# A change to a kernel

A Trainium2 kernel in raw Bass. Each change is traced through the code before it is run; then its result is given, and at the end why.

## The inputs

From the reference program:

~~~python
D_MODEL = 1024
BATCH = 1
SEQ = 1024
DEPTH = 2
DEC_BATCH = 8
DEC_SEQ = 4
PAST_LEN = 1024
PAGE_SIZE = 128
HEAD_DIM = 128
N_MEM = 256
ML_HEADS = 4
ML_W = ML_HEADS * HEAD_DIM
ML_CHUNK = 128
GM_GROUPS = 4
GM_GW = 128
GM_W = GM_GROUPS * GM_GW
GM_CHUNK = 128
AT_HEADS = 8
AT_KV_HEADS = 2
AT_W = AT_HEADS * HEAD_DIM
KV_W = AT_KV_HEADS * HEAD_DIM
IDX_HEADS = 8
IDX_DIM = 64
TOPK_MAX = 256
Q_BLOCK = 128
XA_HEADS = 4
XA_W = XA_HEADS * HEAD_DIM
ROPE_THETA = 500000.0
ROPE_FRAC = 4
NORM_EPS = 1e-6
N_EVEN = (DEPTH + 1) // 2
N_ODD = DEPTH // 2
EVEN_SPLITS = (ML_W, ML_W, ML_W, ML_W, ML_HEADS, ML_HEADS, ML_W,
               GM_W, GM_W, GM_W,
               XA_W, XA_W)
ODD_SPLITS = (AT_W, KV_W, KV_W, AT_W,
              IDX_HEADS * IDX_DIM, IDX_HEADS, IDX_DIM,
              XA_W, XA_W)
EVEN_IN = sum(EVEN_SPLITS)
ODD_IN = sum(ODD_SPLITS)
EVEN_OUT = ML_W + GM_W + XA_W
ODD_OUT = AT_W + XA_W
kernel_name = 'hybrid_mlstm_gmlp_dsa_decoder_step'
~~~

The reference program's inputs, by name, type and shape:

~~~text
x_prompt: float32 [1, 1024, 1024]
x_sample: float32 [8, 4, 1024]
state_mlstm_C: float32 [1, 8, 4, 128, 128]
state_mlstm_n: float32 [1, 8, 4, 128]
state_mlstm_m: float32 [1, 8, 4]
cache_attn_k: float32 [1, 80, 128, 2, 128]
cache_attn_v: float32 [1, 80, 128, 2, 128]
cache_idx_k: float32 [1, 80, 128, 64]
cache_mem_k: float32 [2, 8, 256, 4, 128]
cache_mem_v: float32 [2, 8, 256, 4, 128]
page_table: int32 [8, 8]
mem_prompt: float32 [1, 256, 1024]
norm_even: float32 [1, 1024]
w_in_even: float32 [1, 1024, 5128]
b_if_even: float32 [1, 8]
mlstm_hnorm: float32 [1, 512]
gmlp_ln_g: float32 [1, 512]
gmlp_ln_b: float32 [1, 512]
gmlp_w: float32 [1, 4, 128, 128]
gmlp_b: float32 [1, 4, 128]
w_out_even: float32 [1, 1536, 1024]
norm_odd: float32 [1, 1024]
w_in_odd: float32 [1, 1024, 4168]
attn_qn: float32 [1, 128]
attn_kn: float32 [1, 128]
w_out_odd: float32 [1, 1536, 1024]
w_mem_kv: float32 [2, 1024, 1024]
mem_qn: float32 [2, 128]
mem_kn: float32 [2, 128]
~~~

## The kernel

This version passes the check below. Parts that the changes do not touch are left out, as marked.

~~~python
import concourse.bass as bass
from concourse import mybir
from contextlib import ExitStack
import numpy as np
F32 = mybir.dt.float32
F32R = mybir.dt.float32r
ALU = mybir.AluOpType
ACT = mybir.ActivationFunctionType
AX = mybir.AxisListType
P = 128
D = 1024
KC = D // P
SEQ = 1024
NB, NT = 8, 4
SMP = NB * NT
TOK = SEQ + SMP
TILES = SEQ // P
HD = 128
NH = 4
MEM = 256
MC = MEM // P
QH, KVH = 8, 2
IH, ID = 8, 64
# ... lines 24 to 30 left out
CW = 512
OUT_CHUNKS = 12
EARLY = 4
# ... lines 34 to 37 left out
class Stage:
# ... lines 39 to 44 left out
    def sb(self, name, shape, dt=F32):
        return self.ctx.enter_context(self.nc.sbuf_tensor(f"{self.name}_{name}", shape, dt))
    def ps(self, name, cols=512):
        return self.ctx.enter_context(self.nc.psum_tensor(f"{self.name}_{name}", [P, cols], F32))
    def sem(self, name, n=None):
        if n is not None:
            return [self.sem(f"{name}{i}") for i in range(n)]
        sem = self.ctx.enter_context(self.nc.semaphore(f"{self.name}_{name}"))
        self.nums.append(sem.num)
        return sem
# ... lines 55 to 67 left out
        for lo, hi in runs:
            self.nc.all_engine_barrier(sems_to_clear=range(lo, hi))
    def block(self, last=False):
# ... lines 71 to 74 left out
        self.eng, self.sem, self.base, self.n, self.per = eng, sem, 0, 0, 0
# ... lines 76 to 81 left out
def split(dve, link, x, hi, lo):
    link(dve.tensor_copy(hi, x))
    return dve.tensor_tensor(lo, x, hi, ALU.subtract)
def products(pe, out, terms):
    last = len(terms) - 1
    for k, ((xh, xl), (wh, wl)) in enumerate(terms):
        pe.matmul(out, xh, wh, start=(k == 0), stop=False)
        pe.matmul(out, xh, wl, start=False, stop=False)
        ins = pe.matmul(out, xl, wh, start=False, stop=(k == last))
# ... lines 91 to 100 left out
def other_constants(G, c, link):
# ... lines 102 to 129 left out
    select(G, link, c.head_row[:, :, :], [[1, NH], [0, P]], 0, -1, ALU.is_equal, 0.0)
# ... lines 131 to 136 left out
def bc(ap, axis, n):
    ap = ap.unsqueeze(axis)
    return ap.broadcast_to([n if i == axis else x for i, x in enumerate(ap.shape)])
def heads(ap, n=NH):
    return ap.rearrange("p (h d) -> p h d", h=n)
EARLY_SLICES = (4, 5, 6)
RAW_LOADS_EVEN = 20
def early_w(c, k):
    return c.scratch[:, D * (k + 1):D * (k + 2)]
# ... lines 146 to 158 stand in the diff
        yl = [s.sb(f"yT_lo{u}", [P, YC, P], F32R) for u in range(2)]
        xb = [s.sb(f"x{u}", [P, D]) for u in range(2)]
        x = lambda t: c.scratch[:, D * t:D * t + D] if t < 2 else xb[t % 2][0:rows_in(t), :]
# ... lines 162 to 174 stand in the diff
        def _(sp):
            def load_y(t):
                if t >= 3:
                    sp.wait_ge(tr, t - 2)
                sp.dma_start(yb[t % 2][0:rows_in(t), :], c.y_even[cols_in(t), :]).then_inc(y_in[t % 2], 16)
            def load_x(t):
                if t >= 4:
                    sp.wait_ge(stored[t % 2], 16 * (t // 2 - 1))
# ... lines 183 to 196 stand in the diff
                load_y(t)
                load_x(t)
        @block.gpsimd
        def _(pool):
            G = nc.gpsimd
# ... lines 202 to 213 stand in the diff
                v = c.ssq[:, t:t + 1]
                pool.wait_ge(sqd, t + 1)
# ... lines 216 to 219 left out
        def _(pe):
            T = nc.tensor
# ... lines 222 to 255 stand in the diff
            product(0, range(3, 4), split=True)
            product(1, range(4))
            for k in range(4, YC):
                product(0, range(k, k + 1), split=True)
                product(1, range(k, k + 1))
                if k == 8:
                    turned(2)
# ... lines 263 to 269 stand in the diff
                    T.transpose(c.banks[:, D * t + P * k:D * t + P * k + P], x(t)[:, P * k:P * k + P], c.ident[:, :])
            sample()
        @block.scalar
        def _(act):
            A = nc.scalar.activation
            def upper(t, parts=range(3)):
                u, rows = t % 2, rows_in(t)
                for j in parts:
                    if j == 0 and t:
                        act.wait_ge(tr, t)
                    if j == 0 and t >= 2:
                        act.wait_ge(mm, t - 1)
# ... lines 282 to 299 stand in the diff
                w_upper(k)
# ... lines 301 to 307 stand in the diff
                A(junk, x(t), ACT.Square, accum_out=c.ssq[:, t:t + 1]).then_inc(sqd, 1)
            for t in range(2, TILES):
                upper(t + 1)
                store(t)
            store(L)
            act.wait_ge(stored[0], 16 * 3)
            act.wait_ge(stored[1], 16 * 2)
        @block.vector
        def _(dve):
            V = nc.vector
            link = Link(dve, dch)
# ... lines 319 to 336 stand in the diff
                V.tensor_tensor(x(t), psO[t % 2][:, :], x(t), ALU.add).then_inc(add, 1)
            def scale(t):
# ... lines 339 to 347 stand in the diff
                w_lower(k)
            lower(2)
# ... lines 350 to 352 left out
            for t in range(2, TILES):
                lower(t + 1)
# ... lines 355 to 358 left out
            for j, e in enumerate(halves):
                dve.wait_ge(mm, T1 + j)
                link(V.tensor_tensor(x(L)[:, e], psO[0][SMP:2 * SMP, e], x(L)[:, e], ALU.add))
                V.tensor_tensor(x(L)[:, e], psO[0][0:SMP, e], x(L)[:, e], ALU.add).then_inc(add, 1)
FIRST_ODD = 3
def index_memory(c, L):
# ... lines 365 to 368 left out
    c.ids_in = L.pool_sem("table_in")
# ... lines 370 to 386 left out
def idle():
    while True:
        yield
def front0_plan():
# ... lines 391 to 403 left out
    for s in range(37, 53):
        plan[s].append("cached")
    for s in range(53, 62):
        plan[s].append("state")
    for s in range(61, 79):
        plan[s].append("chunk")
    for s in range(79, 92):
        plan[s].append("mlp")
    return plan
def layer0_front(nc, c, a, o):
    T1, L = TILES + 1, TILES
    COPY, SILU, SIGM = range(3)
# ... lines 416 to 422 stand in the diff
    cols_in = lambda t: slice(P * t, P * t + rows_in(t))
    V1 = HD + 1
# ... lines 425 to 431 stand in the diff
        gates = s.sb("gates", [P, TOK])
        S, X = s.sb("scratch", [P, 7232]), c.scratch
        BF = mybir.dt.bfloat16
        x = [S[:, D * u:D * u + D] for u in range(2)]
# ... lines 436 to 439 left out
        wm = [X[:, 2048 + 512 * r:2560 + 512 * r] for r in range(WM)]
# ... lines 441 to 465 left out
        before, fade = s.sb("m_before", [NH, 16]), s.sb("fade", [NH, 16])
# ... lines 467 to 488 left out
        gw, gwT = (S[:, at:at + 512].rearrange("p (g t) -> p g t", g=NH) for at in (3072, 6672))
        lg, lb = S[:, 5648:6160], S[:, 6160:6672]
# ... lines 491 to 501 stand in the diff
        sqd, rsd, xn, xt, xe, pch, dch = (s.sem(n) for n in ("ssq", "rstd_made", "xn", "transposed", "xT_split",
                                                             "pool_chain", "dve_chain"))
        mem_in, kg_in, wm_in, kst = s.sem("mem_in"), s.sem("key_gammas_and_w_if_in"), s.sem("w_mem_in", WM), s.sem("keys_stored")
# ... lines 505 to 520 left out
        vones, ltr, lqe, lke, lsc, zz, zex, ptd, lmm, vwd, nd, up, cd, gt, hd_, hsd, ssd, hrs, lyd = (s.sem(n) for n in (
# ... lines 522 to 529 left out
        cleared, gwt, gwr, gva, grs, gcen, gvd, gmx, gyd = (s.sem(n) for n in (
# ... lines 531 to 536 left out
        def part(n):
            return sum(kind(i) != COPY for i in range(0, n + 1, T1))
        def evacuated(n):
            of = sum(by_dve(i) == by_dve(n) for i in range(n + 1))
            return (ev_v, of) if by_dve(n) else (ev_a, of)
# ... lines 542 to 568 left out
        def _(sp):
# ... lines 570 to 807 left out
            def load_gu(i):
                t = tile_at(i)
                last = late_gate(i)
# ... lines 811 to 814 left out
                sp.wait_ge(*stored_by(unit_of(E_U if last else E_GB, t)))
                sp.dma_start(u_of(i)[0:rows_in(t), :], c.h_even[cols_in(t), E_U:E_U + CW]).then_inc(gu_in[2 if last else i % 2], 16)
                if not last:
                    sp.dma_start(gg[i % 2][0:rows_in(t), :], c.h_even[cols_in(t), E_GB:E_GB + CW]).then_inc(gu_in[i % 2], 16)
            def store_m(i):
                t = tile_at(i)
                sp.wait_ge(gyd, T1 - 1 if i == T1 - 3 else i + 1)
                done = gst[i % 2] if i < T1 - 1 else c.y_last
                sp.dma_start(c.y_even[cols_in(t), CW:2 * CW], u_of(i)[0:rows_in(t), :]).then_inc(done, 16)
            def loads_mlp():
# ... lines 825 to 838 left out
                for i in range(T1 + 1):
# ... lines 840 to 848 left out
                    if i == 5:
# ... lines 850 to 853 left out
                        sp.dma_start(y0, c.y_even[cols_in(0), :]).then_inc(y0_in, 16)
                    yield
            def dense(n):
# ... lines 857 to 859 left out
                at, t = ORDER[chunk][0], TILE[j]
                sp.wait_ge(*evacuated(n))
# ... lines 862 to 868 stand in the diff
            sp.wait_ge(mystored[0], 16 * 5)
            sp.wait_ge(C0_st[0], 32)
# ... lines 871 to 875 left out
        def _(pool):
            G = nc.gpsimd
            link = Link(pool, pch)
            def load_w(n):
                if n >= RAW:
                    pool.wait_ge(split_d, n - RAW + 1)
                chunk, kk = divmod(n, KC)
                pool.dma_start(raw[n % RAW][:, :], a["w_even"][ORDER[chunk][0] // CW, :, CW * kk:CW * kk + CW]).then_inc(w_in[n % RAW], 16)
# ... lines 884 to 892 left out
            made = Link(pool, c.made)
# ... lines 894 to 979 left out
            def state():
                pool.wait_ge(vmix, NB)
                G.memset(v[1][:, :, HD:V1], 1.0).then_inc(vones, 1)
                for _ in range(7):
                    yield
                gates_of(0)
                yield
                yield
            def chunk():
                for i in range(T1):
                    if i:
                        gates_of(i)
                    squares_of(i)
                    yield
                    rstd_of(i)
                    yield
            def mlp():
# ... lines 997 to 1017 left out
            follow(plan, UNITS, dense, norm=rstds(), keys=keys(), gates=idle(), rows=idle(), mem=squares_mem(), turn=idle(),
                   cached=squares_cached(), state=state(), chunk=chunk(), mlp=mlp())
        @block.tensor
        def _(pe):
# ... lines 1022 to 1165 left out
            def cacheds():
# ... lines 1167 to 1226 left out
            def state():
# ... lines 1228 to 1307 left out
            def chunk():
                turned_qk(1)
                yield
                chunk_scores(1)
                yield
                for i in range(1, T1):
                    chunk_mix(i)
                    if i + 1 < T1:
                        turned_qk(i + 1)
                    yield
                    chunk_update(i)
                    if i + 1 < T1:
                        chunk_scores(i + 1)
                    yield
            def mlp():
# ... lines 1323 to 1331 left out
                def mixed(i):
# ... lines 1333 to 1340 left out
                    ins.then_inc(gmx, 1)
                for i in range(T1 - 1):
                    mixed(i)
                    if i == T1 - 2:
# ... lines 1345 to 1347 left out
                        for j in range(OUT_CHUNKS):
                            T.transpose(c.banks[:, P * j:P * j + P], y0[:, P * j:P * j + P], c.ident[:, :])
# ... lines 1350 to 1353 left out
            follow(plan, UNITS, dense, norm=norms(), keys=keys(), gates=gate_rows(), rows=idle(), mem=mems(), turn=turn(),
                   cached=cacheds(), state=state(), chunk=chunk(), mlp=mlp())
        @block.scalar
# ... lines 1357 to 1362 stand in the diff
                    act.wait_ge(*stored_by(n - ST))
                if in_parts(n):
                    ins = A(st[n % ST][0:SMP, :], psD[n % 2][SMP:2 * SMP, :], ACT.Copy)
                    if kind(n) == COPY:
                        ins.then_inc(tanhs, 1)
                        return
                    ins.then_inc(parts, 1)
                    act.wait_ge(whole, part(n))
                if by_dve(n):
                    A(st[n % ST][0:rows, :], psD[n % 2][0:rows, :], ACT.Tanh).then_inc(tanhs, 1)
                else:
                    A(st[n % ST][0:rows, :], psD[n % 2][0:rows, :], ACT.Copy).then_inc(ev_a, 1)
# ... lines 1375 to 1382 left out
            def w_upper(n):
                act.wait_ge(w_in[n % RAW], 16 * (n // RAW + 1))
                A(wh[:, n, :], raw[n % RAW][:, :], ACT.Copy).then_inc(upper, 1)
            def x_upper(j):
                act.wait_ge(xt, j + 1)
                for h in range(2):
                    rows = rows_in(TILE[j])
                    A(xh[:, 4 * h:4 * h + 4, cols_in(TILE[j])], heads(psB[:, 512 * h:512 * h + 512])[:, :, 0:rows], ACT.Copy).then_inc(upper, 1)
# ... lines 1391 to 1489 left out
            def cacheds():
                front(TILES)
                yield
                for n in range(NB):
                    act.wait_ge(ktr, 2 * n + 1)
                    if n == 0:
                        act.wait_ge(od, TILES)
                    A(ckT[:, :, 0:P], heads(psC[:, 0:512]), ACT.Copy, scale=qn2[:, 0:1]).then_inc(kca, 1)
                    yield
                exps(TILES)
                for _ in range(7):
                    yield
            def state():
                act.wait_ge(ltr, 1)
                A(sqT, psB[:, 0:P], ACT.Copy).then_inc(lqe, 1)
                yield
                act.wait_ge(zz, 1)
                A(sZ, sZ, ACT.Exp).then_inc(zex, 1)
                yield
                for _ in range(5):
                    yield
                act.wait_ge(it2, NH)
                A(sT, psB[:, 512:512 + P], ACT.Copy).then_inc(itc, 1)
                yield
                act.wait_ge(it3, 1)
                for h in range(NH):
                    ins = A(num[0:SMP, h, 0:HD], psB[0:SMP, P * h:P * h + P], ACT.Copy, scale=col(L, W_, h))
                ins.then_inc(ind, 1)
                yield
# ... lines 1519 to 1534 left out
            def chunk():
                queries_of(1)
                yield
                exps_of(1)
                yield
                for i in range(1, T1):
                    inter_of(i)
                    if i + 1 < T1:
                        queries_of(i + 1)
                    yield
# ... lines 1545 to 1552 stand in the diff
            link = Link(dve, dch)
            def slice_w(n):
                chunk, r, from_ = n // KC, n % RING, raw[n % RAW]
                dve.wait_ge(w_in[n % RAW], 16 * (n // RAW + 1))
                if n >= RING:
                    was, kk = divmod(n - RING, KC)
                    if kk < KC // 2:
                        dve.wait_ge(freed, KC // 2 * was + kk + 1)
                    else:
                        dve.wait_ge(mm, T1 * (was + 1))
                if ORDER[chunk][1] != COPY:
                    link(V.tensor_scalar(wh[:, r, :], from_[:, :], 0.5, None, ALU.mult))
                    V.scalar_tensor_tensor(wl[:, r, :], from_[:, :], 0.5, wh[:, r, :], ALU.mult, ALU.subtract).then_inc(split_d, 1)
# ... lines 1566 to 1571 stand in the diff
                    acc = psD[n % 2][0:SMP, :]
                    dve.wait_ge(parts, part(n))
                    V.tensor_tensor(acc, acc, st[n % ST][0:SMP, :], ALU.add).then_inc(whole, 1)
                if chunk + 1 < len(ORDER):
# ... lines 1576 to 1581 left out
                if by_dve(n):
                    dve.wait_ge(tanhs, evacuated(n)[1])
                    y = st[n % ST][0:rows, :]
                    if kind(n) == COPY:
                        V.tensor_tensor(y, y, psD[n % 2][0:SMP, :], ALU.add).then_inc(ev_v, 1)
                    elif kind(n) == SILU:
                        V.scalar_tensor_tensor(y, y, 1.0, psD[n % 2][0:rows, :], ALU.add, ALU.mult).then_inc(ev_v, 1)
                    else:
                        V.tensor_scalar(y, y, 1.0, 0.5, ALU.add, ALU.mult).then_inc(ev_v, 1)
            def norms():
# ... lines 1592 to 1596 left out
                def w_lower(n):
                    dve.wait_ge(upper, n + 1 + 2 * (n >= RAW))
                    V.tensor_tensor(wl[:, n, :], raw[n % RAW][:, :], wh[:, n, :], ALU.subtract).then_inc(split_d, 1)
                def x_lower(j):
                    t = TILE[j]
                    for h in range(2):
                        k4, from_ = slice(4 * h, 4 * h + 4), heads(psB[:, 512 * h:512 * h + 512])[:, :, 0:rows_in(t)]
                        dve.wait_ge(upper, RAW + 1 + h if j == 0 else KC + 3 + h)
# ... lines 1605 to 1773 left out
            def cacheds():
                sums(TILES)
                dve.wait_ge(qe, T1)
                dve.wait_ge(ystored[1], 16 * 4)
                dve.wait_ge(qt, TILES)
                for g in range(NH):
                    ins = V.tensor_tensor(qTm[:, g, :, :], bc(qTs[:, g, :], 1, NB), c.seq_cols[:, :, :], ALU.mult)
                ins.then_inc(masked, 1)
                yield
                for n in range(NB):
                    dve.wait_ge(ktr, 2 * n + 2)
                    if n == 0:
                        dve.wait_ge(od, TILES)
                    V.tensor_scalar(ckT[:, :, P:2 * P], heads(psC[:, 512:1024]), qn2[:, 0:1], None, ALU.mult).then_inc(kcd, 1)
                    if n == 1:
                        each_rstd()
                    yield
                maxima(TILES)
                dve.wait_ge(ex, T1)
                V.reciprocal(rows_tot[:, :], rows_tot[:, :]).then_inc(rcp, 1)
                dve.wait_ge(rcp, T1)
                V.tensor_scalar(pr[:, 0:MEM], pr[:, 0:MEM], rows_tot[:, :], None, ALU.mult).then_inc(pn, 1)
                yield
                dve.wait_ge(pt, T1)
                for j in range(MC):
                    V.tensor_tensor(pTm[j], bc(heads(psC[:, P * j:P * j + P]), 2, NB), bc(c.seq_cols[:, :, :], 1, NH), ALU.mult).then_inc(pm, 1)
                for _ in range(5):
                    yield
                gated_rows()
                yield
# ... lines 1804 to 1842 left out
            def state():
# ... lines 1844 to 1923 left out
            def chunk():
                keys_of(1)
                yield
                V.memset(C, 0.0).then_inc(cd, 1)
                exponents(1)
                mean_squares(0)
                weights(1)
                yield
                for i in range(1, T1):
                    y_of(i - 1)
                    values(i)
                    total(i)
                    h_of(i)
                    if i + 1 < T1:
                        keys_of(i + 1)
                    yield
                    if i + 1 < T1:
                        exponents(i + 1)
                    mean_squares(i)
                    state_of(i)
                    if i + 1 < T1:
                        weights(i + 1)
                    yield
            def norm(i):
# ... lines 1948 to 1952 left out
                V.tensor_scalar(y[0:rows, :], y[0:rows, :], mv[u][0:rows, 0:1], mv[u][0:rows, 1:2],
                                ALU.subtract, ALU.mult).then_inc(gcen, 1)
            def mixed(i):
                u, rows = i % 2, rows_in(TILE[i])
                dve.wait_ge(gmx, i + 1)
# ... lines 1958 to 1963 left out
            def gated(i):
                u, rows = i % 2, rows_in(TILE[i])
                gate = st[(UNITS - T1 + i) % ST] if late_gate(i) else gg[u]
                V.tensor_tensor(u_of(i)[0:rows, :], u_of(i)[0:rows, :], gate[0:rows, :], ALU.mult).then_inc(gyd, 1)
            def mlp():
# ... lines 1969 to 1973 left out
                V.tensor_tensor(gwT, heads(psA[:, 0:512]), bc(c.causal[:, :], 1, NH), ALU.mult).then_inc(gwr, 1)
                dve.wait_ge(ws_in, 40 * 16)
                V.tensor_tensor(ws[:, :, :], ws[:, :, :], bc(c.causal[0:SMP, 0:SMP], 1, NH), ALU.mult).then_inc(gwr, 1)
                norm(1)
                yield
                for i in range(T1):
                    if i == T1 - 2:
                        mixed(T1 - 2)
                        dve.wait_ge(*evacuated(UNITS - 2))
                        gated(T1 - 2)
                        mixed(T1 - 1)
                    if 0 < i < T1 - 1:
                        mixed(i - 1)
                        gated(i - 1)
# ... lines 1988 to 1995 stand in the diff
def front_plan():
    UNITS = 8 * (TILES + 1)
# ... lines 1998 to 2024 left out
def layer1_front(nc, c, a, o):
    T1, B, FIRST, K, N = TILES + 1, TILES, TOPK // P, TOPK, PAST + NT
    ORDER = ((3, False), (4, False), (7, True), (0, False), (1, False), (2, False), (5, True), (6, True))
    WK, RING, RAW, ST, PAGED = IH + ID, 12, 4, 3, 3
    UNITS = len(ORDER) * T1
# ... lines 2030 to 2042 left out
    cols_in = lambda t: slice(P * t, P * t + rows_in(t))
    plan, amid = front_plan()
    with Stage(nc, "front") as s:
        xh, xl = s.sb("xT_hi", [P, KC, TOK + SMP], F32R), s.sb("xT_lo", [P, KC, TOK], F32R)
        wh, wl = (s.sb(n, [P, RING, CW], F32R) for n in ("w_hi", "w_lo"))
        raw = c.raw
        st = [s.sb(f"st{r}", [P, CW]) for r in range(ST)]
# ... lines 2050 to 2097 left out
        psD = [s.ps(f"acc{u}") for u in range(2)]
# ... lines 2099 to 2101 left out
        split_d, freed, mm, ev_a, ev_v, tanhs, stored = (
            s.sem("weights_split"), s.sem("slices_free"), s.sem("products"), s.sem("evacuated_by_act"),
            s.sem("evacuated_by_dve"), s.sem("tanhs"), s.sem("stored", ST))
# ... lines 2105 to 2125 left out
        xhi, whi = s.sem("first_xT_upper"), s.sem("first_weights_upper")
# ... lines 2127 to 2140 left out
        def part(n):
            return sum(ORDER[m // T1][1] for m in range(2 * T1 - 2, n + 1, T1))
        def evacuated(n):
            of = sum(by_dve(m) == by_dve(n) for m in range(n + 1))
            return (ev_v, of) if by_dve(n) else (ev_a, of)
# ... lines 2146 to 2306 left out
        def _(pool):
            G = nc.gpsimd
            link, link2 = Link(pool, pch), Link(pool, pch2)
            def load_w(q):
                if q >= RAW:
                    pool.wait_ge(split_d, q - RAW + 1)
                chunk, k = divmod(q, KC)
                pool.dma_start(raw[q % RAW][:, :], a["w_odd"][ORDER[chunk][0], :, CW * k:CW * k + CW]).then_inc(c.raw_in[q % RAW], 16)
# ... lines 2315 to 2329 left out
            def rstds():
# ... lines 2331 to 2334 left out
                for t in range(2, T1):
# ... lines 2336 to 2339 left out
                    link(G.tensor_tensor(v, v, c.eps[0:rows, 0:1], ALU.add))
                    G.tensor_tensor(r, v, c.half[0:rows, 0:1], ALU.pow).then_inc(rsd, 1)
# ... lines 2342 to 2347 stand in the diff
                    pool.wait_ge(wkd, t + 1)
                    pool.wait_ge(rope_in, 32)
# ... lines 2350 to 2437 left out
            follow(plan, UNITS, dense, amid, norm=rstds(), prep=rotates(), smp=doubles(), index=blocks(), find=idle(), mem=squares_mem(),
                   cached=squares_cached(), qk=heads_ready(), copy=idle(), cached_copy=idle(), decide=idle())
        @block.tensor
        def _(pe):
            T = nc.tensor
            def half(n, side):
# ... lines 2444 to 2461 left out
                for k in range(KC // 2 * side, KC // 2 * side + KC // 2):
# ... lines 2463 to 2471 left out
                    else:
                        T.matmul(out[0:rows, :], xh[:, k, to], wh[:, r, :], start=(k == 0), stop=False, skip_group_check=True)
                        T.matmul(out[0:rows, :], xh[:, k, to], wl[:, r, :], start=False, stop=False, skip_group_check=True)
                        ins = T.matmul(out[0:rows, :], xl[:, k, to], wh[:, r, :], start=False, stop=(k == KC - 1),
                                       skip_group_check=True)
# ... lines 2477 to 2612 left out
            def cacheds():
# ... lines 2614 to 2672 left out
        def _(act):
# ... lines 2674 to 2722 left out
            def w_upper(q):
                from_, there = slice_in(q)
                act.wait_ge(*there)
                A(wh[:, q, :], from_, ACT.Copy).then_inc(whi, 1)
# ... lines 2727 to 2857 left out
            def cacheds():
                front(TILES)
                yield
                act.wait_ge(qn_in, 16)
                for b in range(NB):
                    act.wait_ge(ktr, 2 * b + 1)
                    if b == 0:
                        act.wait_ge(od, TILES)
                    A(ckT[:, :, 0:P], heads(psC[:, 0:512]), ACT.Copy, scale=qn[:, 0:1]).then_inc(kca, 1)
                    yield
                for _ in range(7):
                    yield
# ... lines 2870 to 2973 left out
                def w_lower(q):
                    dve.wait_ge(whi, q + 1 + (q >= KC // 2))
                    V.tensor_tensor(wl[:, q, :], slice_in(q)[0], wh[:, q, :], ALU.subtract).then_inc(split_d, 1)
# ... lines 2977 to 3311 left out
def layer1_back(nc, c, a, o):
    T1, L, B = TILES + 1, TILES, TILES
    SC = HD ** -0.5
    QK, H10, N = (QH + KVH) * HD, QH + KVH, PAST + NT
    JOBS, UNITS, KRING, TRING, RAW = QH * B, 16, 4, 6, 4
# ... lines 3317 to 3320 left out
    cols_in = lambda t: slice(P * t, P * t + rows_in(t))
    block_of = lambda g: g // QH
    width = lambda g: (block_of(g) + 1) * P
    halves = lambda g: [(k, min(512, width(g) - k)) for k in range(0, width(g), 512)]
# ... lines 3325 to 3331 left out
    with Stage(nc, "back") as s:
        with Stage(nc, "back_first") as first:
            G = first.sb("smp", [P, 2 * OUT_CHUNKS * D])
            F = first.sb("scratch", [P, 7168])
        wh, wl = (s.sb(n, [P, OUT_CHUNKS, D], F32R) for n in ("w_hi", "w_lo"))
# ... lines 3337 to 3369 left out
        yh, yl = ([t[:, at:at + 1536].rearrange("p (k q) -> p k q", q=P) for t in yt] for at in (0, 1536))
        psS, psX = s.ps("s", 1024), s.ps("x", 1024)
        psT, psO = c.banks[:, 0:1024], c.banks[:, 1024:2048]
# ... lines 3373 to 3379 left out
        made, vst, outs = s.sem("made"), s.sem("v_stored"), s.sem("outs")
        g_in, stored = s.sem("gate_in", 2), s.sem("y_stored", 2)
# ... lines 3382 to 3389 left out
        y_in, x_in, ytr, yhi, ylo, mm, add, fin = (s.sem("y_in", 2), s.sem("x_in", 2), s.sem("y_transposed"), s.sem("upper"), s.sem("lower"),
                                                   s.sem("products"), s.sem("sums_added"), s.sem("out_stored", 2))
# ... lines 3392 to 3529 left out
            def load_x(j):
                t, u = TILE[j], j % 2
                if j >= 2:
                    sp.wait_ge(fin[u], 16 * (j // 2))
                sp.dma_start(x[u][0:rows_in(t), :], x_rows(t)).then_inc(x_in[u], 16)
# ... lines 3535 to 3642 left out
        def _(pe):
# ... lines 3644 to 3670 left out
            def smp_scores(m):
# ... lines 3672 to 3676 left out
                for n in range(KVH):
                    for q in range(4):
                        u, e = 4 * m + q, slice(32 * q, 32 * q + 32)
                        ins = T.matmul(bankY[e, :], qz[:, n, seq_of(u), e], skT[u % TRING][:, n, :], start=(n == 0), stop=(n == 1),
                                       skip_group_check=True)
# ... lines 3682 to 3792 left out
            def product(j):
                rows, u = rows_in(TILE[j]), j % 2
                acc = (psS, psO)[u]
# ... lines 3796 to 3802 left out
                for k in range(0 if j == T1 - 1 else OUT_CHUNKS):
                    for e in HALVES:
                        if j == 0:
                            T.matmul(acc[0:2 * SMP, e], yh[0][:, k, 0:2 * SMP], wh[:, k, e], start=(k == 0), stop=False, skip_group_check=True)
                            ins = T.matmul(acc[0:2 * SMP, e], yh[0][:, k, 0:2 * SMP], wl[:, k, e], start=False, stop=(k == OUT_CHUNKS - 1),
                                           skip_group_check=True)
# ... lines 3809 to 3811 left out
                        ins = T.matmul(acc[0:rows, e], yl[u][:, k, 0:rows], wh[:, k, e], start=False, stop=(k == OUT_CHUNKS - 1),
                                       skip_group_check=True)
# ... lines 3814 to 3833 left out
        def _(act):
# ... lines 3835 to 3925 left out
            def upper(j):
                u, rows = j % 2, rows_in(TILE[j])
                if j >= 2:
                    act.wait_ge(mm, j - 1)
                for m, bank in enumerate((psT[:, 0:512], bankX, bankY)):
                    act.wait_ge(ytr, 3 * j + m + 1)
                    A(yh[u][:, 4 * m:4 * m + 4, 0:rows], heads(bank)[:, :, 0:rows], ACT.Copy).then_inc(yhi, 1)
# ... lines 3933 to 3942 left out
        def _(dve):
            V = nc.vector
            link = Link(dve, dch)
            def preps():
                for todo in STEPS:
                    for p, step in todo:
# ... lines 3949 to 3957 left out
                        if step == 2:
                            dve.wait_ge(rsd, 1)
                            link(V.tensor_tensor(y, y, bc(ssq[u][0:rows, :], 2, HD), ALU.mult))
                            for lo, hi, j, n in ((0, QH * HD, 0, QH), (QH * HD, QK, 1, KVH)):
                                part = heads(qk[u][0:rows, lo:hi], n)
# ... lines 3963 to 4073 left out
            def lower(j):
                u, rows = j % 2, rows_in(TILE[j])
                for m, bank in enumerate((psT[:, 0:512], bankX, bankY)):
                    dve.wait_ge(yhi, 3 * j + m + 1)
                    to = yl[u][:, 4 * m:4 * m + 4, 0:rows] if j else yh[0][:, 4 * m:4 * m + 4, SMP:2 * SMP]
                    V.tensor_tensor(to, heads(bank)[:, :, 0:rows], yh[u][:, 4 * m:4 * m + 4, 0:rows], ALU.subtract).then_inc(ylo, 1)
# ... lines 4080 to 4107 left out
def decoder(nc, a, o, stop=99):
    c = Names()
    with Stage(nc, "all") as st, nc.allow_non_contiguous_dma(reason="columns of a few hundred elements"):
# ... lines 4111 to 4123 left out
        keysT1, vals1 = st.sb("mem_keysT1", [P, NH, MEM]), st.sb("mem_vals1", [P, MC, NH * HD])
# ... lines 4125 to 4127 left out
        c.y_even = nc.dram_tensor("y_even", [TOK, 1536], F32).ap()
        c.y_odd = nc.dram_tensor("y_odd", [TOK, 1536], F32).ap()
        c.bias_rows = nc.dram_tensor("bias_rows", [SMP, 8, PAST + NT], F32).ap()
        c.x1 = nc.dram_tensor("x1", [TOK, D], F32).ap()
        X = st
        c.scratch = X.sb("scratch", [P, 5120])
        c.raw = [X.sb(f"w{u}", [P, CW])[:, :] for u in range(4)]
        c.ssq, c.rstd = X.sb("ssq", [P, 2]), X.sb("rstd", [P, 2])
        c.lowest, c.over = X.sb("lowest", [P, 7]), X.sb("over", [P, 7])
        S, H = c.scratch, QH + KVH
# ... lines 4138 to 4141 left out
        c.qk_ssq = [S[:, 5024 + H * u:5024 + H * u + H] for u in range(2)]
        c.key_page = lambda r, p: c.raw[2 * r + p // 2][:, 256 * (p % 2):256 * (p % 2) + 256]
        c.banks = X.ps("banks", 2048)
# ... lines 4145 to 4161 stand in the diff
            layer1_front(nc, c, a, o)
            if stop < 8: return
            layer1_back(nc, c, a, o)
def laid_out(inputs):
    f = {n: np.ascontiguousarray(v) for n, v in inputs.items()}
    def chunks(w, columns):
        k = w.reshape(KC, P, -1).transpose(1, 0, 2)
        return np.ascontiguousarray(np.stack([k[:, :, q:q + CW] for q in columns]).reshape(len(columns), P, KC * CW))
# ... lines 4170 to 4206 left out
~~~

## The check

Each version is built for the chip and then run in the instruction-level simulator with its race detector on. The run must end, and the outputs must be finite and agree with the reference within bounds. A version can fail by a data race, a semaphore race, a deadlock, NaN or inf, wrong values, a read of memory that it has not written, or a refusal by the build. The simulator fills memory that was never written with NaN and refuses most reads of bytes that still belong to an earlier tile.

## Change 1, to the kernel above

~~~diff
--- before.py
+++ after.py
@@ -146,13 +146,21 @@
 def early_slice(c, q):
     at = 3584 + CW * (q - EARLY_SLICES[0])
     return c.scratch[:, at:at + CW]
+def next_w(c, part, k):
+    ring = c.ring[part]
+    at = 2 * k - 2 if k else NEXT_SLOT
+    return ring[:, at:at + 2, :].rearrange("p r n -> p (r n)")
+def next_y(c, part, j):
+    return heads(c.ring[part][:, NEXT_SLOT + 2 + j, :])
+RING_EVEN, NEXT_SLOT, IN_RING = 12, 8, 5
 def out_project(nc, c, a):
     T1, L, YC, LATE = TILES + 1, TILES, OUT_CHUNKS, 4
     rows_in = lambda t: P if t < TILES else SMP
     cols_in = lambda t: slice(P * t, P * t + rows_in(t))
     halves = (slice(0, 512), slice(512, 1024))
     with Stage(nc, "out0") as s:
-        wh, wl = (s.sb(n, [P, YC, D], F32R) for n in ("w_hi", "w_lo"))
+        rest = [s.sb(n, [P, YC - IN_RING, D], F32R) for n in ("w_hi", "w_lo")]
+        last = s.sb("last_gate", [P, CW])
         late = [s.sb(f"w{u}", [P, D]) for u in range(LATE)]
         yb = [s.sb(f"y{u}", [P, YC * P]) for u in range(2)]
         yh = [s.sb(f"yT_hi{u}", [P, YC, P], F32R) for u in range(2)]
@@ -162,13 +170,20 @@
         gam, junk = c.scratch[:, 2048:3072], c.scratch[:, 3072:3584].bitcast(mybir.dt.bfloat16)
         w = lambda k: early_w(c, k) if k < EARLY else late[k % LATE][:, :]
         psT = c.banks[:, 0:512 * 3]
-        psO = [s.ps(f"acc{u}", D) for u in range(2)]
+        psO = [s.ps("acc0", D), c.acc]
+        last_acc, last_y = psO[1][:, 512:1024], c.scratch[:, 512:1024]
         late_in = s.pool_sem("w_in", LATE)
         y_in, x_in, first_in, kept, stored = (s.sem(n, 2) for n in ("y_in", "x_in", "first_x_in", "first_x_stored", "x_stored"))
         tr, hi, lo, mm, add = (s.sem(n) for n in ("transposed", "upper", "lower", "products", "sums"))
         whi, pieces, gam_in, sqd, rsd, xn = (s.sem(n) for n in ("w_upper", "w_split", "gamma_in", "squares", "rstd_made", "x_normed"))
         pch, dch = s.sem("pool_chain"), s.sem("dve_chain")
+        ltd, lgd, lyd = s.sem("last_tanh"), s.sem("last_gate_made"), s.sem("last_y")
         block = s.block()
+        def w_part(part, k):
+            return next_w(c, part, k) if k < IN_RING else rest[part][:, k - IN_RING, :]
+        wh, wl = (lambda k: w_part(0, k)), (lambda k: w_part(1, k))
+        def y_part(part, t, k):
+            return next_y(c, part, k // 4)[:, k % 4, :] if t == 0 and k < 8 else (yh, yl)[part][t % 2][:, k, :]
         def w_there(k):
             return (c.early_in[k // 2], 32) if k < EARLY else (late_in[k % LATE], 16 * (k // LATE))
         @block.sync
@@ -183,14 +198,15 @@
                 src = a["x_sample"].rearrange("b t d -> (b t) d") if t == L else a["x_prompt"][0, cols_in(t), :]
                 sp.dma_start(x(t), src).then_inc((first_in if t < 2 else x_in)[t % 2], 16)
             load_y(1)
-            sp.wait_ge(c.y_last, 16)
-            load_x(0)
+            load_x(1)
+            sp.wait_ge(lyd, 1)
+            sp.dma_start(c.y_even[cols_in(TILES - 1), CW:2 * CW], last_y).then_inc(c.y_last, 16)
             load_y(2)
             load_x(2)
             load_x(3)
-            sp.wait_ge(pieces, 2)
-            load_x(1)
-            sp.wait_ge(pieces, 3)
+            sp.wait_ge(c.y_last, 16)
+            load_x(0)
+            sp.wait_ge(pieces, 1)
             sp.dma_start(gam, a["norm_odd"].to_broadcast([P, D])).then_inc(gam_in, 16)
             load_y(3)
             for t in range(4, T1):
@@ -202,12 +218,12 @@
             link = Link(pool, pch)
             for k in range(EARLY, YC):
                 if k >= EARLY + LATE:
-                    pool.wait_ge(pieces, k - LATE + 2)
+                    pool.wait_ge(pieces, k - LATE)
                 pool.dma_start(w(k), a["w_out_even"][:, k, :]).then_inc(late_in[k % LATE], 16)
             first = lambda q: a["w_odd"][FIRST_ODD, :, CW * q:CW * q + CW]
             for q in range(4):
                 pool.dma_start(c.raw[q][:, :], first(q)).then_inc(c.raw_in[q], 16)
-            pool.wait_ge(pieces, EARLY + 1)
+            pool.wait_ge(pieces, EARLY - 1)
             for q in EARLY_SLICES:
                 pool.dma_start(early_slice(c, q), first(q)).then_inc(c.early_slices_in, 16)
             for t in range(2):
@@ -222,34 +238,36 @@
             def turned(t):
                 rows = rows_in(t)
                 pe.wait_ge(y_in[t % 2], 16 * ((t + 1) // 2))
-                pe.wait_ge(lo, 3 * t)
+                pe.wait_ge(lo, 3 * t - 2)
                 for k in range(YC):
                     ins = T.transpose(psT[:, P * k:P * k + rows], yb[t % 2][0:rows, P * k:P * k + P], c.ident[0:rows, 0:rows])
                 ins.then_inc(tr, 1)
             def product(t, ks, split=False):
                 u = t % 2
                 for k in ks:
+                    if k == 0 and t == 1:
+                        pe.wait_ge(lgd, 1)
                     if k == 0 and t >= 2:
                         pe.wait_ge(add, t - 1)
-                    if k % 4 == 0:
-                        pe.wait_ge(lo, 3 * t + k // 4 + 1)
-                    for n, e in enumerate(halves):
-                        if split:
-                            pe.wait_ge(pieces, k + 2 if k else n + 1)
+                    if k % 4 == 0 and (t or k >= 8):
+                        pe.wait_ge(lo, 3 * t + k // 4 - 1)
+                    for e in halves:
+                        if split and k:
+                            pe.wait_ge(pieces, k)
                         out = psO[u][:, e]
-                        T.matmul(out, yh[u][:, k, :], wh[:, k, e], start=(k == 0), stop=False, skip_group_check=True)
-                        T.matmul(out, yh[u][:, k, :], wl[:, k, e], start=False, stop=False, skip_group_check=True)
-                        ins = T.matmul(out, yl[u][:, k, :], wh[:, k, e], start=False, stop=(k == YC - 1), skip_group_check=True)
+                        T.matmul(out, y_part(0, t, k), wh(k)[:, e], start=(k == 0), stop=False, skip_group_check=True)
+                        T.matmul(out, y_part(0, t, k), wl(k)[:, e], start=False, stop=False, skip_group_check=True)
+                        ins = T.matmul(out, y_part(1, t, k), wh(k)[:, e], start=False, stop=(k == YC - 1), skip_group_check=True)
                     if k == YC - 1:
                         ins.then_inc(mm, 1)
             def sample():
                 pe.wait_ge(add, T1 - 2)
-                pe.wait_ge(lo, 3 * T1)
+                pe.wait_ge(lo, 3 * T1 - 2)
                 for e in halves:
                     out = psO[L % 2][0:2 * SMP, e]
                     for k in range(YC):
-                        T.matmul(out, yh[L % 2][:, k, 0:2 * SMP], wh[:, k, e], start=(k == 0), stop=False)
-                        ins = T.matmul(out, yh[L % 2][:, k, 0:2 * SMP], wl[:, k, e], start=False, stop=(k == YC - 1))
+                        T.matmul(out, yh[L % 2][:, k, 0:2 * SMP], wh(k)[:, e], start=(k == 0), stop=False)
+                        ins = T.matmul(out, yh[L % 2][:, k, 0:2 * SMP], wl(k)[:, e], start=False, stop=(k == YC - 1))
                     ins.then_inc(mm, 1)
             product(0, range(3), split=True)
             turned(1)
@@ -263,7 +281,7 @@
             for t in range(2, TILES):
                 turned(t + 1)
                 product(t, range(YC))
-            pe.wait_ge(lo, 3 * T1)
+            pe.wait_ge(lo, 3 * T1 - 2)
             for t in range(2):
                 pe.wait_ge(xn, t + 1)
                 for k in range(KC):
@@ -282,18 +300,15 @@
                     A(yh[u][:, 4 * j:4 * j + 4, 0:rows], heads(psT[:, 512 * j:512 * j + 512])[:, :, 0:rows], ACT.Copy).then_inc(hi, 1)
             def w_upper(k):
                 act.wait_ge(*w_there(k))
-                if k == 0:
-                    for e in halves:
-                        A(wh[:, k, e], w(k)[:, e], ACT.Copy).then_inc(whi, 1)
-                    return
-                A(wh[:, k, :], w(k), ACT.Copy).then_inc(whi, 1)
+                A(wh(k), w(k), ACT.Copy).then_inc(whi, 1)
             def store(t):
                 act.wait_ge(add, t + 1 + (t == L))
                 done = kept[t] if t < 2 else stored[t % 2] if t < TILES - 1 else c.x1_last
                 act.dma_start(c.x1[cols_in(t), :], x(t)).then_inc(done, 16)
-            for k in range(EARLY):
-                if k < 3:
-                    upper(0, range(k, k + 1))
+            w_upper(1)
+            A(last[:, :], last_acc, ACT.Tanh).then_inc(ltd, 1)
+            upper(0, range(2, 3))
+            for k in range(2, EARLY):
                 w_upper(k)
             upper(1)
             for k in range(EARLY, YC):
@@ -301,7 +316,7 @@
             upper(2)
             store(0)
             store(1)
-            act.wait_ge(pieces, 4)
+            act.wait_ge(pieces, 2)
             for t in range(2):
                 if t:
                     act.wait_ge(sqd, 1)
@@ -319,18 +334,13 @@
             def lower(t, parts=range(3)):
                 u, rows = t % 2, rows_in(t)
                 for j in parts:
-                    dve.wait_ge(hi, 3 * t + j + 1)
+                    dve.wait_ge(hi, 3 * t + j - 1)
                     to = yl[u][:, 4 * j:4 * j + 4, 0:rows] if rows == P else yh[u][:, 4 * j:4 * j + 4, SMP:2 * SMP]
                     V.tensor_tensor(to, heads(psT[:, 512 * j:512 * j + 512])[:, :, 0:rows], yh[u][:, 4 * j:4 * j + 4, 0:rows],
                                     ALU.subtract).then_inc(lo, 1)
             def w_lower(k):
-                if k == 0:
-                    for n, e in enumerate(halves):
-                        dve.wait_ge(whi, n + 1)
-                        V.tensor_tensor(wl[:, k, e], w(k)[:, e], wh[:, k, e], ALU.subtract).then_inc(pieces, 1)
-                    return
-                dve.wait_ge(whi, k + 2)
-                V.tensor_tensor(wl[:, k, :], w(k), wh[:, k, :], ALU.subtract).then_inc(pieces, 1)
+                dve.wait_ge(whi, k)
+                V.tensor_tensor(wl(k), w(k), wh(k), ALU.subtract).then_inc(pieces, 1)
             def sums(t):
                 dve.wait_ge(mm, t + 1)
                 dve.wait_ge(*((first_in[t], 16) if t < 2 else (x_in[t % 2], 16 * (t // 2))))
@@ -339,9 +349,13 @@
                 dve.wait_ge(kept[t], 16)
                 dve.wait_ge(rsd, t + 1)
                 V.scalar_tensor_tensor(x(t), x(t), c.rstd[:, t:t + 1], gam, ALU.mult, ALU.mult).then_inc(xn, 1)
-            for k in range(EARLY):
-                if k < 3:
-                    lower(0, range(k, k + 1))
+            w_lower(1)
+            dve.wait_ge(ltd, 1)
+            V.scalar_tensor_tensor(last[:, :], last[:, :], 1.0, last_acc, ALU.add, ALU.mult).then_inc(lgd, 1)
+            lower(0, range(2, 3))
+            dve.wait_ge(lgd, 1)
+            V.tensor_tensor(last_y, last_y, last[:, :], ALU.mult).then_inc(lyd, 1)
+            for k in range(2, EARLY):
                 w_lower(k)
             lower(1)
             for k in range(EARLY, YC):
@@ -416,7 +430,7 @@
     ORDER = ((E_XQ, COPY), (E_GX, SILU), (E_Q, COPY), (E_K, COPY), (E_V, COPY), (E_O, SIGM), (E_GA, SILU), (E_VB, COPY),
              (E_U, COPY), (E_GB, SILU))
     AT = {col: chunk for chunk, (col, _) in enumerate(ORDER)}
-    RING, RAW, ST, WM = 12, 4, 3, 4
+    RING, RAW, ST, WM = RING_EVEN, 4, 3, 4
     UNITS = len(ORDER) * T1
     TILE = [L] + list(range(L))
     rows_in = lambda t: P if t < TILES else SMP
@@ -425,7 +439,7 @@
     plan = front0_plan()
     with Stage(nc, "layer0") as s:
         xh, xl = s.sb("xT_hi", [P, KC, TOK + SMP], F32R), s.sb("xT_lo", [P, KC, TOK], F32R)
-        wh, wl = (s.sb(n, [P, RING, CW], F32R) for n in ("w_hi", "w_lo"))
+        wh, wl = c.ring
         raw = c.raw
         st = [s.sb(f"st{r}", [P, CW]) for r in range(ST)]
         wif = s.sb("w_if", [P, 2, KC, 36], F32R)
@@ -491,11 +505,11 @@
         y0 = S[:, 3584:5120]
         ws, bs, bss = s.sb("ws", [SMP, NH, SMP]), s.sb("bs", [P, NH]), s.sb("bss", [SMP, NH])
         stats, mv = ([s.sb(f"{n}{u}", [P, w]) for u in range(2)] for n, w in (("stats", 6), ("mv", 2)))
-        psD = [s.ps(f"acc{u}") for u in range(2)]
+        psD = [c.acc[:, 512 * u:512 * u + 512] for u in range(2)]
         psA, psB, psC = s.ps("a", 1024), c.banks[:, 0:1024], c.banks[:, 1024:2048]
         w_in, split_d, freed, mm, ev_a, ev_v, tanhs, stored = (
             c.raw_in, s.sem("weights_split"), s.sem("slices_free"), s.sem("products"), s.sem("evacuated_by_act"),
-            s.sem("evacuated_by_dve"), s.sem("tanhs"), s.sem("stored", ST))
+            s.sem("evacuated_by_dve"), s.sem("tanhs_then_next_upper"), s.sem("stored", ST))
         parts, whole = s.sem("sample_parts"), s.sem("sample_whole")
         x_in, gam_in = s.sem("x_in", 2), s.sem("gamma_in")
         upper = s.sem("first_upper")
@@ -862,7 +876,6 @@
                 sp.dma_start(c.h_even[cols_in(t), at:at + CW], st[n % ST][0:rows_in(t), :]).then_inc(stored[n % ST], 16)
             follow(plan, UNITS, dense, norm=loads_norm(), keys=loads_keys(), gates=idle(), rows=loads_rows(), mem=loads_mem(),
                    turn=idle(), cached=loads_cached(), state=loads_state(), chunk=loads_chunk(), mlp=loads_mlp())
-            store_m(T1 - 1)
             for n in range(UNITS - ST, UNITS - 1):
                 sp.wait_ge(*stored_by(n))
             sp.wait_ge(outs, 16 * 6)
@@ -1357,6 +1370,8 @@
         def _(act):
             A = nc.scalar.activation
             def dense(n):
+                if n == UNITS - 1:
+                    return
                 rows = rows_in(TILE[n % T1])
                 act.wait_ge(mm, n + 1)
                 if n >= ST:
@@ -1545,8 +1560,19 @@
                     if i + 1 < T1:
                         exps_of(i + 1)
                     yield
+            def next_uppers():
+                for _ in range(10):
+                    yield
+                act.wait_ge(mm, T1 * (len(ORDER) - 1))
+                act.wait_ge(c.early_in[0], 32)
+                A(next_w(c, 0, 0), early_w(c, 0), ACT.Copy).then_inc(tanhs, 1)
+                act.wait_ge(gmx, T1)
+                for j in range(2):
+                    A(next_y(c, 0, j), heads(c.banks[:, 512 * j:512 * j + 512]), ACT.Copy).then_inc(tanhs, 1)
+                while True:
+                    yield
             follow(plan, UNITS, dense, norm=squares(), keys=keys(), gates=idle(), rows=rows(), mem=mems(), turn=turn(),
-                   cached=cacheds(), state=state(), chunk=chunk(), mlp=idle())
+                   cached=cacheds(), state=state(), chunk=chunk(), mlp=next_uppers())
         @block.vector
         def _(dve):
             V = nc.vector
@@ -1566,6 +1592,8 @@
                 else:
                     split(V, link, from_[:, :], wh[:, r, :], wl[:, r, :]).then_inc(split_d, 1)
             def dense(n):
+                if n == UNITS - 1:
+                    return
                 chunk, j = divmod(n, T1)
                 rows = rows_in(TILE[j])
                 if in_parts(n) and kind(n) != COPY:
@@ -1988,8 +2016,12 @@
                     if i + 2 < T1:
                         norm(i + 2)
                     yield
-                dve.wait_ge(*evacuated(UNITS - 1))
-                gated(T1 - 1)
+                tanhs_of_units = evacuated(UNITS - 1)[1] - 1
+                dve.wait_ge(tanhs, tanhs_of_units + 1)
+                V.tensor_tensor(next_w(c, 1, 0), early_w(c, 0), next_w(c, 0, 0), ALU.subtract)
+                for j in range(2):
+                    dve.wait_ge(tanhs, tanhs_of_units + 2 + j)
+                    V.tensor_tensor(next_y(c, 1, j), heads(c.banks[:, 512 * j:512 * j + 512]), next_y(c, 0, j), ALU.subtract)
                 yield
             follow(plan, UNITS, dense, norm=norms(), keys=keys(), gates=gate_rows(), rows=rows(), mem=mems(), turn=turn(),
                    cached=cacheds(), state=state(), chunk=chunk(), mlp=mlp())
@@ -2342,6 +2374,7 @@
                     yield
                 yield
             def rotates():
+                pool.wait_ge(c.x1_last, 32)
                 for t in range(T1):
                     rows, u = rows_in(t), t % 2
                     pool.wait_ge(*evacuated(t))
@@ -4145,17 +4178,20 @@
         c.raw_in, c.early_in = X.pool_sem("raw_in", 4), X.pool_sem("early_w_in", EARLY // 2)
         c.early_slices_in, c.x1_last, c.y_last = X.pool_sem("early_slices_in"), X.sem("x1_then_k_last"), X.sem("y_even_then_gate_last")
         c.k_last, c.gate_last = c.x1_last, c.y_last
-        with Stage(nc, "even") as E:
-            c.neg_sj = E.sb("neg_sj", [P, P])
-            c.neg_smp = E.sb("neg_smp", [SMP, SMP])
-            c.head_row = E.sb("head_row", [NH, NH, P])
-            c.causal = E.sb("causal", [P, P])
-            c.made = st.sem("made")
-            c.keysT = [E.sb("mem_keysT0", [P, NH, MEM]), keysT1]
-            c.vals = [E.sb("mem_vals0", [P, MC, NH * HD]), vals1]
-            layer0_front(nc, c, a, o)
-            if stop < 6: return
-        out_project(nc, c, a)
+        with Stage(nc, "ring") as W:
+            c.ring = [W.sb(n, [P, RING_EVEN, CW], F32R) for n in ("w_hi", "w_lo")]
+            c.acc = W.ps("acc", D)
+            with Stage(nc, "even") as E:
+                c.neg_sj = E.sb("neg_sj", [P, P])
+                c.neg_smp = E.sb("neg_smp", [SMP, SMP])
+                c.head_row = E.sb("head_row", [NH, NH, P])
+                c.causal = E.sb("causal", [P, P])
+                c.made = st.sem("made")
+                c.keysT = [E.sb("mem_keysT0", [P, NH, MEM]), keysT1]
+                c.vals = [E.sb("mem_vals0", [P, MC, NH * HD]), vals1]
+                layer0_front(nc, c, a, o)
+                if stop < 6: return
+            out_project(nc, c, a)
         if stop < 7: return
         with Stage(nc, "odd") as L:
             index_memory(c, L)
~~~

### Trace

1. The hunks in order.
- Helpers: `next_w` maps slice k onto two slots of `c.ring`; `next_y` onto slots 10, 11.
- `out_project` memory: `wh, wl` shrink to `rest` (7 slices); new `last`; `psO[1]` becomes `c.acc`; `last_acc`, `last_y`; semaphores `ltd`, `lgd`, `lyd`.
- Sync queue: `load_x(1)` first, a store of `last_y` on `c.y_last`, `load_x(0)` after it; `pieces` counts lowered by 2.
- Pool, PE, ACT, DVE: `pieces`/`whi` lowered by 2, `lo`/`hi` lowered by 2; slice 0 and parts 0, 1 of tile 0 dropped; tanh and gate of the last unit added.
- `layer0_front`: weights in `c.ring`, `psD` in `c.acc`, `store_m(T1 - 1)` removed, last unit's evacuation skipped on ACT and DVE, `next_uppers` and its DVE lowers added.
- `layer1_front`: `pool.wait_ge(c.x1_last, 32)` at the head of `rotates`.
- `decoder`: stage "ring" around both even phases.

2. Ring slots. `next_w` gives k=0 slots 8-9, k=1 slots 0-1, k=2 slots 2-3, k=3 slots 4-5, k=4 slots 6-7; `next_y` slots 10, 11. All twelve are distinct. In layer 0, slice n sits at n % 12: chunk 9 (72..79) uses slots 0..7, chunk 8 (64..71) uses 4..11. `act.wait_ge(mm, T1 * (len(ORDER) - 1))` is mm ≥ 81, the end of chunk 8, so slots 8..11 are free of PE readers. Slots 0..7 are written only in the next stage. The operands are legal: ACT Copy into F32R and DVE subtract with one PSUM input.

3. `tanhs` in layer 0. ACT skips unit 89, so the unit count ends at `evacuated(89)[1] - 1`, provided unit 89 is `by_dve` (its definition is left out; it is SILU). The three new increments must follow all unit increments. UNITS = 90, and mlp steps lie at s = 79..91, thirteen of them. `next_uppers` yields ten times and works in its eleventh, s = 89. Where `follow` evacuates unit n relative to step s is left out. With no lag or a lag of one, unit 88 is issued by then. DVE waits for +1, +2, +3 match the three Copies one by one. `act.wait_ge(gmx, T1)` guards the y0 transposes if the increment left out after them is the ninth; eight come from `mixed(0..7)`. Nothing printed contradicts this.

4. `pieces` and `whi`. `w_lower(k)` for k = 1..11 now gives pieces = k, `w_upper(k)` gives whi = k.
- PE `wait_ge(pieces, k)`: slice k split.
- Pool k=8: pieces ≥ 4 frees `late[0]` (slice 4); k=11: pieces ≥ 7 frees `late[3]`.
- `early_w(k)` is scratch 1024(k+1)..; `gam` 2048:3072 is slice 1, waited with pieces ≥ 1. `junk` 3072:3584 is slice 2, pieces ≥ 2. Early slices 3584:5120 cover slices 2, 3, pieces ≥ 3.
- `x(1)` = scratch 1024:2048 is `early_w(0)`, last read in layer 0, behind the stage barrier, so `load_x(1)` needs no wait.
All counts agree.

5. `hi` and `lo`. Part (0,2) gives 1; (1,0) gives 2; (t,j) gives 3t+j-1; (8,2) gives 25 = 3·9-2. `turned(1)` waits lo ≥ 1, the read of psT 1024:1536 by `lower(0, 2)`; banks 0:1024 were read in layer 0. `product(0, k=8)` waits lo ≥ 1, `product(1, k=0)` lo ≥ 2, `product(7, k=8)` lo ≥ 22 = (7,2). Consistent throughout.

6. `last_acc`. Unit 89 wrote `psD[1]` = `c.acc[:, 512:1024]`, which persists. ACT reads it (`ltd`), DVE reads it after `ltd` (`lgd`), PE overwrites it in `product(1, k=0)` after `lgd`. One engine at a time uses the bank. The expression (tanh+1)·acc matches the SILU branch, and `TILE[8]` = 7 matches `cols_in(TILES - 1)` with 128 rows.

7. `last_y`. Scratch 512:1024 must be `u_of(T1 - 1)`, whose definition is left out; the old wait on `c.y_last` before `load_x(0)` points to it lying inside `x(0)`. DVE scales it after `lgd`, the store waits `lyd`, `load_x(0)` waits `c.y_last` ≥ 16. `load_y(7)` follows that wait on the sync queue. `c.y_last` still totals 16 for layer 1. No cycle: `lyd` needs only `w_lower(1)`, `ltd` and hi ≥ 1.

8. Removed waits. `load_y(2)` now precedes the `c.y_last` wait; it reads tile 2 rows, stored in layer 0. Dropping `dve.wait_ge(*evacuated(UNITS - 1))` leaves nothing reading `st` for unit 89. The new DVE subtracts carry no increment and rely on the stage barrier, which PE passes before `product(0)`.

9. Space. PSUM: banks 4 + `c.acc` 2 + `psA` 2 = 8 in layer 0; 4 + 2 + `acc0` 2 = 8 in `out_project`. SBUF in `out_project`: ring 48 KiB + `rest` 56 KiB + `last` 2 KiB = 106 KiB against 96 KiB before. The stage sums to 106 + 16 + 12 + 12 + 12 + 8 = 166 KiB; printed global tensors add 4 + 8 + 20 + 8 = 40 KiB if `vals1` is 2·512·4 = 4 KiB this is 4 + 4 + 20 + 8 = 36 KiB, giving 202 KiB plus unprinted constants. The limit is about 208 KiB and the total cannot be formed. Layer 0 holds the same bytes as before.

10. The new wait `pool.wait_ge(c.x1_last, 32)`. In `out_project`, `store(7)` and `store(8)` each add 16 to `c.x1_last`, so 32 is reached by those two stores, possibly after layer 1 begins. The semaphore is also `c.k_last`. Can a later increment meet the wait? A k store would raise the count to 48. If it were unordered with this wait, 32 could be met by one x1 store plus the k store. The k increment lines are left out. The name "x1_then_k_last" indicates k stores follow the x1 waits; layer 1 must load x1 tiles 7 and 8 on its sync queue after waiting for 32. The printed lines show no conflict. Its purpose fits the moved layout: the freed `xb` buffers, still being stored from, now lie at other addresses. Whether other layer-1 tensors overlap `xb` and are written before those stores finish is not printed.

11. Weighing. Every printed count closes. Open points are unprinted: overlap of layer-1 tensors with the shifted `xb` still being read by `store(7)`/`store(8)` (data race, possible), the `tanhs` order at step 89, and SBUF space. The riskiest new access is the write of ring slots 8-9 in `next_uppers`, closed by `act.wait_ge(mm, T1 * (len(ORDER) - 1))`. The version is expected to pass.

Verdict before the run: it passes the check (chance of passing: 62 in 100).

### Result

The version passed the check. It also gave the right result on a Trainium2 chip.

## Why change 1 passed

A near version read memory that it had not written, or went out of bounds:

~~~text
RuntimeError: Attempt to read data for psum tensor out0_acc1 (id: 5) accessed memory that's potentially conflicting with
  - layer0_acc1 (line 48, 
~~~

From that version to this one:

~~~diff
--- before.py
+++ after.py
@@ -171,5 +171,5 @@
         w = lambda k: early_w(c, k) if k < EARLY else late[k % LATE][:, :]
         psT = c.banks[:, 0:512 * 3]
-        psO = [s.ps(f"acc{u}", D) for u in (1, 0)][::-1]
+        psO = [s.ps("acc0", D), c.acc]
         last_acc, last_y = psO[1][:, 512:1024], c.scratch[:, 512:1024]
         late_in = s.pool_sem("w_in", LATE)
@@ -506,5 +506,5 @@
         ws, bs, bss = s.sb("ws", [SMP, NH, SMP]), s.sb("bs", [P, NH]), s.sb("bss", [SMP, NH])
         stats, mv = ([s.sb(f"{n}{u}", [P, w]) for u in range(2)] for n, w in (("stats", 6), ("mv", 2)))
-        psD = [s.ps(f"acc{u}") for u in range(2)]
+        psD = [c.acc[:, 512 * u:512 * u + 512] for u in range(2)]
         psA, psB, psC = s.ps("a", 1024), c.banks[:, 0:1024], c.banks[:, 1024:2048]
         w_in, split_d, freed, mm, ev_a, ev_v, tanhs, stored = (
@@ -2375,4 +2375,5 @@
                 yield
             def rotates():
+                pool.wait_ge(c.x1_last, 32)
                 for t in range(T1):
                     rows, u = rows_in(t), t % 2
@@ -4180,4 +4181,5 @@
         with Stage(nc, "ring") as W:
             c.ring = [W.sb(n, [P, RING_EVEN, CW], F32R) for n in ("w_hi", "w_lo")]
+            c.acc = W.ps("acc", D)
             with Stage(nc, "even") as E:
                 c.neg_sj = E.sb("neg_sj", [P, P])
~~~

The most fragile access is the read of `last_acc` in `out_project`. ACT and DVE skip unit 89 in `layer0_front` (`if n == UNITS - 1: return`), so its sum stays in `psD[89 % 2]` across the stage boundary, and `A(last[:, :], last_acc, ACT.Tanh)` reads it before any matmul of the new stage writes there.

It holds because writer and reader name one tensor. `c.acc = W.ps("acc", D)` lives in stage "ring", which encloses both phases; `psD[1]` is `c.acc[:, 512:1024]`, and `psO[1][:, 512:1024]` is the same slice. `pe.wait_ge(lgd, 1)` keeps `product(1)` off those bytes until ACT and DVE have read them.

The near version gave each stage its own accumulators and allocated `for u in (1, 0)`, likely so that `out0_acc1` would land on the freed `layer0_acc1`. The message names these two tensors; the Tanh is the first read of `out0_acc1` in the printed code, and no matmul writes there before `lgd`. The near version also lacked `pool.wait_ge(c.x1_last, 32)`, which has no part in this message. The rule comes from the message and the check: the simulator refuses most reads under a new tensor of bytes that still belong to an earlier one. The Trainium skill, "PSUM — Partial Sum Buffer", says PSUM data persists until rewritten, so the near version might have read the right sum on a chip; no such run is shown.

The trace in hindsight. The forecast was right. Step 6 decided it by tying `psD[1]` and `last_acc` to the same slice of `c.acc`; steps 4 and 5 recount correctly. Step 11 ranked the ring write as riskiest, while the near version failed at the `last_acc` read.

Step 9 first wrote "4 + 8 + 20 + 8 = 40 KiB"; `vals1` is 4 KiB and the sum 36 KiB, as the same sentence then gave.

Steps 3, 7 and 10 rested on left-out lines (`by_dve`, `follow`, `u_of`, the k stores), and the purpose given for the `c.x1_last` wait is a guess. The result settles SBUF space; the run met no fault in the `tanhs` order or at `xb`.

To carry over. When a change moves the evacuation of a PSUM sum or the use of an SBUF slice into a later stage, check that writer and reader use the same tensor, allocated in a scope enclosing both stages. Most reads of a new tensor placed at the old address are refused by the simulator when they come before it has been written.
